# A change to a kernel

A Trainium2 kernel in Tile. Each change is traced through the code before it is run; then its result is given, and at the end why.

## The inputs

From the reference program:

~~~python
D_MODEL = 1024
BATCH = 1
SEQ = 512
DEPTH = 1
MEM_LEN = 256
CHUNK = 128
A_GROUPS = 8
A_WIDTH = D_MODEL
A_GROUP_DIM = A_WIDTH // A_GROUPS
SB_HEADS = 8
SB_HEAD_DIM = D_MODEL // SB_HEADS
SB_WIDTH = SB_HEADS * SB_HEAD_DIM
Q_BLOCK = 128
MEM_HEADS = 4
MEM_HEAD_DIM = 128
MEM_WIDTH = MEM_HEADS * MEM_HEAD_DIM
N_EXPERTS = 64
TOP_K = 8
N_GROUPS = 8
TOPK_GROUPS = 4
EXPERT_HIDDEN = 256
SHARED_HIDDEN = 256
ROUTED_SCALE = 2.5
MOE_BLOCK = 256
LN_EPS = 1e-5
ALPHA = (2 * DEPTH) ** 0.25
BETA = (8 * DEPTH) ** -0.25
IN_WIDTH = 2 * A_WIDTH + 3 * SB_WIDTH + 2 * D_MODEL
kernel_name = "hybrid_gmlp_stickbreak_mem_moe_deepnorm"
_drawn_inputs = setup_inputs
def setup_inputs(seed: int = 0) -> dict:
    key = jax.random.key(seed)
    ks = jax.random.split(key, 32)
    f32 = jnp.float32
    def nrm(k, shape, scale):
        return jax.random.normal(k, shape, f32) * scale
    return {
        "x": nrm(ks[0], (BATCH, SEQ, D_MODEL), 1.0),
        "mem": nrm(ks[1], (BATCH, MEM_LEN, D_MODEL), 1.0),
        "ln_in_g": 1.0 + nrm(ks[2], (D_MODEL,), 0.02),
        "ln_in_b": nrm(ks[3], (D_MODEL,), 0.02),
        "w_in": nrm(ks[4], (DEPTH, D_MODEL, IN_WIDTH), D_MODEL ** -0.5),
        "b_in": nrm(ks[5], (DEPTH, IN_WIDTH), 0.02),
        "ln_v_g": 1.0 + nrm(ks[6], (DEPTH, A_WIDTH), 0.02),
        "ln_v_b": nrm(ks[7], (DEPTH, A_WIDTH), 0.02),
        "w_spatial": nrm(ks[8], (DEPTH, A_GROUPS, CHUNK, CHUNK), CHUNK ** -0.5),
        "b_spatial": 1.0 + nrm(ks[9], (DEPTH, A_GROUPS, CHUNK), 0.02),
        "w_out": nrm(ks[10], (DEPTH, D_MODEL, D_MODEL), BETA * D_MODEL ** -0.5),
        "ln1_g": 1.0 + nrm(ks[11], (DEPTH, D_MODEL), 0.02),
        "ln1_b": nrm(ks[12], (DEPTH, D_MODEL), 0.02),
        "w_mem_q": nrm(ks[13], (DEPTH, D_MODEL, MEM_WIDTH), D_MODEL ** -0.5),
        "w_mem_kv": nrm(ks[14], (DEPTH, D_MODEL, 2 * MEM_WIDTH), D_MODEL ** -0.5),
        "w_mem_o": nrm(ks[15], (DEPTH, MEM_WIDTH, D_MODEL), BETA * MEM_WIDTH ** -0.5),
        "ln2_g": 1.0 + nrm(ks[16], (DEPTH, D_MODEL), 0.02),
        "ln2_b": nrm(ks[17], (DEPTH, D_MODEL), 0.02),
        "w_router": nrm(ks[18], (DEPTH, D_MODEL, N_EXPERTS), D_MODEL ** -0.5),
        "router_bias": nrm(ks[19], (DEPTH, N_EXPERTS), 0.01),
        "w_exp_gate": nrm(ks[20], (DEPTH, N_EXPERTS, D_MODEL, EXPERT_HIDDEN), D_MODEL ** -0.5),
        "w_exp_up": nrm(ks[21], (DEPTH, N_EXPERTS, D_MODEL, EXPERT_HIDDEN), D_MODEL ** -0.5),
        "w_exp_down": nrm(ks[22], (DEPTH, N_EXPERTS, EXPERT_HIDDEN, D_MODEL), BETA * EXPERT_HIDDEN ** -0.5),
        "w_sh_gate": nrm(ks[23], (DEPTH, D_MODEL, SHARED_HIDDEN), D_MODEL ** -0.5),
        "w_sh_up": nrm(ks[24], (DEPTH, D_MODEL, SHARED_HIDDEN), D_MODEL ** -0.5),
        "w_sh_down": nrm(ks[25], (DEPTH, SHARED_HIDDEN, D_MODEL), BETA * SHARED_HIDDEN ** -0.5),
        "ln3_g": 1.0 + nrm(ks[26], (DEPTH, D_MODEL), 0.02),
        "ln3_b": nrm(ks[27], (DEPTH, D_MODEL), 0.02),
    }
def setup_inputs(seed=0):
    import zlib
    import numpy as np
    out = dict(_drawn_inputs(seed))
    spreads = {}
    factors = {'ln_v_g': 3.783, 'ln_v_b': 4.184, 'b_spatial': 4.178, 'ln3_g': 2.801, 'ln3_b': 3.118}
    for name, (base, spread) in spreads.items():
        noise = np.random.default_rng([zlib.crc32(name.encode()), seed]).standard_normal(out[name].shape)
        drawn = base * np.exp(spread * noise) if base else spread * noise
        out[name] = __import__('jax').numpy.asarray(drawn.astype(out[name].dtype))
    for name, factor in factors.items():
        out[name] = (out[name] * factor).astype(out[name].dtype)
    return out
~~~

## The kernel

This version passes the check below.

~~~python
from contextlib import ExitStack
from itertools import chain
import concourse.bass as bass
import concourse.tile as tile
from concourse import mybir
from concourse.masks import make_identity
from concourse._compat import with_exitstack
FT = mybir.dt.float32
FR = mybir.dt.float32r
BF = mybir.dt.bfloat16
I32 = mybir.dt.int32
AF = mybir.ActivationFunctionType
OP = mybir.AluOpType
PSUM = bass.MemoryType.PSUM
DRAM = bass.MemoryType.DRAM
T = 512
D = 1024
KC = 8
NCH = 4
H = 8
MH = 4
ML = 256
NE = 64
EH = 256
ALPHA = 2.0 ** 0.25
EPS = 1e-5
SCALE = 128.0 ** -0.5
NEG = -1e30
@with_exitstack
def decoder_layer(ctx: ExitStack, tc: tile.TileContext, I, out, dbg=None):
    nc = tc.nc
    dbg = dbg or {}
    cp = ctx.enter_context(tc.tile_pool(name="cp", bufs=1))
    wq = ctx.enter_context(tc.tile_pool(name="wq", bufs=4))
    pp = ctx.enter_context(tc.tile_pool(name="pp", bufs=1, space=PSUM))
    dp = ctx.enter_context(tc.tile_pool(name="dp", bufs=1, space=DRAM))
    sm = ctx.enter_context(tc.tile_pool(name="sm", bufs=4))
    wr = ctx.enter_context(tc.tile_pool(name="wr", bufs=2))
    xp_ctx = ctx.enter_context(ExitStack())
    xp = xp_ctx.enter_context(tc.tile_pool(name="xp", bufs=1))
    x2d = dp.tile([T, D], FT, name="x2d")
    accd = dp.tile([T, D], FT, name="accd")
    x2dv = x2d.rearrange("(c t) d -> t c d", t=128)
    accdv = accd.rearrange("(c t) d -> t c d", t=128)
    def accps(i=None):
        return pp.tile([128, 512], FT, name="acc", tag="a", bufs=4)
    def trps():
        return pp.tile([128, 512], FT, name="trp", tag="b", bufs=2)
    def zps():
        return pp.tile([128, 512], FT, name="zp", tag="c", bufs=2)
    idf = cp.tile([128, 128], FT, name="idf")
    make_identity(nc, idf)
    mhalf = cp.tile([128, 1], FT, name="mhalf")
    nc.vector.memset(mhalf, -0.5)
    def bcast(src, n):
        return bass.AP(tensor=src.tensor, offset=src.offset, ap=[[0, 128], [1, n]])
    def split(hi, lo, src):
        nc.scalar.copy(hi, src)
        nc.vector.tensor_sub(lo, src, hi.bitcast(FT))
    def mm3(ps, s, m, start, stop):
        nc.tensor.matmul(ps, s[0], m[0], start=start, stop=False)
        nc.tensor.matmul(ps, s[0], m[1], start=False, stop=False)
        nc.tensor.matmul(ps, s[1], m[0], start=False, stop=stop)
    def wpieces(view, K, N):
        per = min(K, 4096 // N)
        kk = max(1, 1024 // N)
        for k0 in range(0, K, per):
            r = wr.tile([128, per, N], FT, name="wraw", tag="w")
            for k1 in range(0, per, per // 2):
                nc.sync.dma_start(r[:, k1:k1 + per // 2], view[:, k0 + k1:k0 + k1 + per // 2])
            for k1 in range(0, per, kk):
                hi = wq.tile([128, kk, N], FR, name="whi", tag="h")
                lo = wq.tile([128, kk, N], FR, name="wlo", tag="l")
                split(hi, lo, r[:, k1:k1 + kk])
                for j in range(kk):
                    yield k0 + k1 + j, (hi[:, j], lo[:, j])
    def resident(view, K, N):
        return [w for _, w in wpieces(view, K, N)]
    def ln_load(g, b):
        gt = xp.tile([128, D], FT, name="lng", tag="lng")
        bt = xp.tile([128, D], FT, name="lnb", tag="lnb")
        nc.sync.dma_start(gt, bcast(g, D))
        nc.sync.dma_start(bt, bcast(b, D))
        return gt, bt
    def layer_norm(dst, src, gb):
        st = sm.tile([128, 2, 6], FT, name="st", tag="st")
        for j in range(2):
            nc.vector.bn_stats(st[:, j], src[:, j * 512:(j + 1) * 512])
        mv = sm.tile([128, 2], FT, name="mv", tag="mv")
        nc.vector.bn_aggr(mv, st)
        rs = sm.tile([128, 1], FT, name="rs", tag="rs")
        nc.vector.tensor_scalar(rs, mv[:, 1:2], EPS, None, op0=OP.add)
        nc.gpsimd.tensor_tensor(rs, rs, mhalf, op=OP.pow)
        nc.vector.scalar_tensor_tensor(dst, src, mv[:, 0:1], gb[0], op0=OP.subtract, op1=OP.mult)
        nc.vector.scalar_tensor_tensor(dst, dst, rs, gb[1], op0=OP.mult, op1=OP.add)
    xTh = xp.tile([128, KC, T], FR, name="xTh")
    xTl = xp.tile([128, KC, T], FR, name="xTl")
    X = xp.tile([128, NCH, D], FT, name="X")
    def residual(c, n0, ps, sums):
        sl = X[:, c, n0:n0 + 512]
        nc.vector.scalar_tensor_tensor(sl, sl, ALPHA, ps, op0=OP.mult, op1=OP.add,
                                       accum_out=sums[:, c, n0 // 512:n0 // 512 + 1])
    def norm_in(c, gb, junk):
        nm = sm.tile([128, 1], FT, name="nm", tag="nm")
        nc.scalar.activation(junk, X[:, c], AF.Identity, accum_out=nm)
        nc.vector.tensor_scalar(nm, nm, -1.0 / D, None, op0=OP.mult)
        norm_tail(c, nm, gb, junk)
    def residual_norm(c, sums, gb, junk):
        nm = sm.tile([128, 1], FT, name="nm", tag="nm")
        nc.vector.tensor_scalar(nm, sums[:, c, 0:1], sums[:, c, 1:2], -1.0 / D, op0=OP.add, op1=OP.mult)
        norm_tail(c, nm, gb, junk)
    def norm_tail(c, nm, gb, junk):
        sq = sm.tile([128, 1], FT, name="sq", tag="sq")
        nc.scalar.activation(junk, X[:, c], AF.Square, bias=nm, accum_out=sq)
        nc.vector.tensor_scalar(sq, sq, 1.0 / D, EPS, op0=OP.mult, op1=OP.add)
        nc.gpsimd.tensor_tensor(sq, sq, mhalf, op=OP.pow)
        nc.vector.scalar_tensor_tensor(X[:, c], X[:, c], nm, gb[0], op0=OP.add, op1=OP.mult)
        nc.vector.scalar_tensor_tensor(X[:, c], X[:, c], sq, gb[1], op0=OP.mult, op1=OP.add)
    def xs(k, c):
        return xTh[:, k, c * 128:(c + 1) * 128], xTl[:, k, c * 128:(c + 1) * 128]
    def xm(k):
        return xTh[:, k], xTl[:, k]
    def transpose_split(hi, lo, src, c):
        sv = src.rearrange("t (p k) -> t k p", k=KC)
        for k0 in range(0, KC, 4):
            ps = trps().rearrange("p (k t) -> p k t", k=4)
            for k in range(4):
                nc.tensor.transpose(ps[:, k], sv[:, k0 + k], idf)
            sl = (slice(None), slice(k0, k0 + 4), slice(c * 128, (c + 1) * 128))
            split(hi[sl], lo[sl], ps)
    mp_ctx = ctx.enter_context(ExitStack())
    mp = mp_ctx.enter_context(tc.tile_pool(name="mp", bufs=1, side="right"))
    Kf = mp.tile([128, MH, ML], FT, name="Kf")
    Vf = mp.tile([128, 2, 512], FT, name="Vf")
    xv = I["x"][0].rearrange("(c t) d -> t c d", t=128)
    with tc.tile_pool(name="pk", bufs=1) as pk:
        mth = pk.tile([128, KC, ML], FR, name="mth")
        mtl = pk.tile([128, KC, ML], FR, name="mtl")
        mts = []
        w_kv = I["w_mem_kv"][0].rearrange("(p k) n -> p k n", k=KC)
        for c in range(2):
            mt = pk.tile([128, D], FT, name="mt", tag="mt", bufs=2)
            nc.sync.dma_start(mt, I["mem"][0, c * 128:(c + 1) * 128])
            mts.append(mt)
        for c in range(2):
            transpose_split(mth, mtl, mts[c], c)
        wk = wpieces(w_kv[:, :, 0:512], KC, 512)
        w0 = next(wk)
        nc.sync.dma_start(X[:, 0], xv[:, 0])
        gb = ln_load(I["ln_in_g"], I["ln_in_b"])
        junk = pk.tile([128, D], FT, name="junk")
        brow = pk.tile([56, 128], FT, name="brow")
        acc = [accps() for _ in range(MH)]
        for k, w in chain([w0], wk):
            if k == 4:
                for c in range(1, NCH):
                    nc.sync.dma_start(X[:, c], xv[:, c])
                nc.sync.dma_start(brow, I["b_in"][0].rearrange("(j p) -> j p", p=128))
            for j in range(MH):
                js = slice(j * 128, (j + 1) * 128)
                mm3(acc[j][:, 0:ML], (w[0][:, js], w[1][:, js]), (mth[:, k], mtl[:, k]), k == 0, k == KC - 1)
        for j in range(MH):
            nc.scalar.copy(Kf[:, j], acc[j][:, 0:ML])
        bps = zps()
        nc.tensor.transpose(bps[:, 0:56], brow, idf[0:56, 0:56])
        bcol = cp.tile([128, 56], FT, name="bcol")
        nc.vector.tensor_copy(bcol, bps[:, 0:56])
        for c in range(NCH):
            if c % 2 == 0:
                norm_in(c, gb, junk)
            else:
                layer_norm(X[:, c], X[:, c], gb)
            transpose_split(xTh, xTl, X[:, c], c)
        acc = [accps() for _ in range(2)]
        for k, w in wpieces(w_kv[:, :, 512:1024], KC, 512):
            for c in range(2):
                cs = slice(c * 128, (c + 1) * 128)
                mm3(acc[c], (mth[:, k, cs], mtl[:, k, cs]), w, k == 0, k == KC - 1)
        for c in range(2):
            nc.scalar.copy(Vf[:, c], acc[c])
    w_in = I["w_in"][0].rearrange("(p k) n -> p k n", k=KC)
    def proj_tok(view, N, evac):
        acc = [accps() for _ in range(NCH)]
        for k, w in wpieces(view, KC, N):
            for c in range(NCH):
                mm3(acc[c][:, 0:N], xs(k, c), w, k == 0, k == KC - 1)
        for c in range(NCH):
            evac(c, acc[c][:, 0:N])
    def proj_feat(view, N, evac):
        nb = N // 128
        acc = [accps() for _ in range(nb)]
        for k, w in wpieces(view, KC, N):
            for j in range(nb):
                s = (w[0][:, j * 128:(j + 1) * 128], w[1][:, j * 128:(j + 1) * 128])
                mm3(acc[j], s, xm(k), k == 0, k == KC - 1)
        for j in range(nb):
            evac(j, acc[j])
    nmask = cp.tile([128, 128], FT, name="nmask")
    nc.vector.memset(nmask, 0.0)
    nc.gpsimd.affine_select(nmask, nmask, pattern=[[-1, 128]], base=0, channel_multiplier=1,
                            compare_op=OP.is_gt, fill=NEG)
    ones = cp.tile([128, 1], FT, name="ones")
    nc.vector.memset(ones, 1.0)
    yp_ctx = ctx.enter_context(ExitStack())
    yq = yp_ctx.enter_context(tc.tile_pool(name="yq", bufs=1))
    Y = yq.tile([128, H, T], FT, name="Y")
    with tc.tile_pool(name="pb", bufs=1) as pb:
        ATh = pb.tile([128, NCH, T], FR, name="ATh")
        ATl = pb.tile([128, NCH, T], FR, name="ATl")
        nc.vector.memset(ATh[:, 3, 256:384].bitcast(FT), 0.0)
        nc.vector.memset(ATl[:, 3, 256:384].bitcast(FT), 0.0)
        def fm_split(tag, base, dst):
            def evac(j, ps):
                hi = pb.tile([128, T], FR, name=tag + "h", tag=tag + "h", bufs=2)
                lo = pb.tile([128, T], FR, name=tag + "l", tag=tag + "l", bufs=2)
                b = bcol[:, base + j:base + j + 1]
                nc.scalar.activation(hi, ps, AF.Identity, bias=b)
                nc.vector.scalar_tensor_tensor(lo, ps, b, hi.bitcast(FT), op0=OP.add, op1=OP.subtract)
                dst.append((hi, lo))
            return evac
        def attend(h, q, k, v):
            for i in range(NCH):
                n = 128 * (i + 1)
                nn = max(n, 256)
                tq = slice(i * 128, n)
                zp = zps()
                mm3(zp[:, 0:nn], (q[0][:, tq], q[1][:, tq]), (k[0][:, 0:nn], k[1][:, 0:nn]), True, True)
                nc.vector.tensor_tensor(zp[:, tq], zp[:, tq], nmask, op=OP.add)
                be = pb.tile([128, T], FT, name="be", tag="be", bufs=2)
                sy = pb.tile([128, T + 1], FT, name="sy", tag="sy", bufs=1)
                qq = pb.tile([128, T], FT, name="qq", tag="qq", bufs=1)
                nc.scalar.activation(be[:, 0:n], zp[:, 0:n], AF.Sigmoid, scale=SCALE)
                nc.scalar.activation(sy[:, 0:n], zp[:, 0:n], AF.Sigmoid, scale=-SCALE)
                nc.vector.memset(sy[:, n:n + 1], 1.0)
                nc.vector.tensor_tensor_scan(qq[:, 0:n][:, ::-1], sy[:, 1:n + 1][:, ::-1], ones.to_broadcast([128, n]),
                                             1.0, op0=OP.mult, op1=OP.mult)
                nc.vector.tensor_tensor(be[:, 0:n], be[:, 0:n], qq[:, 0:n], op=OP.mult)
                ps = trps().rearrange("p (j t) -> p j t", j=4)
                for j in range(i + 1):
                    nc.tensor.transpose(ps[:, j], be[:, j * 128:(j + 1) * 128], idf)
                split(ATh[:, 0:i + 1, tq], ATl[:, 0:i + 1, tq], ps[:, 0:i + 1])
            yp = zps()
            for j in range(NCH):
                t0 = min(128 * j, 256)
                mm3(yp[:, t0:T], (v[0][:, j], v[1][:, j]), (ATh[:, j, t0:T], ATl[:, j, t0:T]),
                    j == 0, j == NCH - 1)
            nc.vector.tensor_tensor(Y[:, h], Y[:, h], yp, op=OP.mult)
        for hp in range(H // 2):
            c0 = hp * 256
            qs, ks = [], []
            proj_feat(w_in[:, :, 2 * D + c0:2 * D + c0 + 256], 256, fm_split("q", 16 + 2 * hp, qs))
            proj_feat(w_in[:, :, 3 * D + c0:3 * D + c0 + 256], 256, fm_split("k", 24 + 2 * hp, ks))
            vh = pb.tile([128, NCH, 256], FR, name="vh", tag="vh")
            vl = pb.tile([128, NCH, 256], FR, name="vl", tag="vl")
            bvb = pb.tile([128, 256], FT, name="bvb", tag="bvb", bufs=2)
            nc.scalar.dma_start(bvb, bcast(I["b_in"][0, 4 * D + c0:4 * D + c0 + 256], 256))
            def v_evac(c, ps):
                nc.vector.tensor_tensor(ps, ps, bvb, op=OP.add)
                split(vh[:, c], vl[:, c], ps)
            proj_tok(w_in[:, :, 4 * D + c0:4 * D + c0 + 256], 256, v_evac)
            def gate_evac(j, ps):
                h = 2 * hp + j
                nc.scalar.activation(Y[:, h], ps, AF.Sigmoid, bias=bcol[:, 48 + h:49 + h])
            proj_feat(w_in[:, :, 6 * D + c0:6 * D + c0 + 256], 256, gate_evac)
            for j in range(2):
                dl = slice(j * 128, (j + 1) * 128)
                attend(2 * hp + j, qs[j], ks[j], (vh[:, :, dl], vl[:, :, dl]))
    up_ctx = ctx.enter_context(ExitStack())
    up = up_ctx.enter_context(tc.tile_pool(name="up", bufs=1))
    U = up.tile([128, H, T], FT, name="U")
    with tc.tile_pool(name="pa", bufs=1) as pa:
        V = pa.tile([128, NCH, D], FT, name="V")
        bva = pa.tile([128, D], FT, name="bva")
        nc.scalar.dma_start(bva, bcast(I["b_in"][0, D:2 * D], D))
        bsp = pa.tile([128, H, 128], FT, name="bsp")
        nc.scalar.dma_start(bsp.rearrange("p g t -> p (g t)"), bcast(I["b_spatial"][0], D))
        wsp = pa.tile([128, H, 128], FT, name="wsp")
        nc.scalar.dma_start(wsp, I["w_spatial"][0].rearrange("g t s -> t g s"))
        gbv = ln_load(I["ln_v_g"], I["ln_v_b"])
        def v_block(n0):
            def evac(c, ps):
                sl = V[:, c, n0:n0 + 512]
                nc.vector.tensor_tensor(sl, ps, bva[:, n0:n0 + 512], op=OP.add)
                nc.scalar.activation(sl, sl, AF.Gelu)
            proj_tok(w_in[:, :, D + n0:D + n0 + 512], 512, evac)
        def u_block(n0):
            def evac(j, ps):
                h = n0 // 128 + j
                nc.scalar.activation(U[:, h], ps, AF.Gelu, bias=bcol[:, h:h + 1])
            proj_feat(w_in[:, :, n0:n0 + 512], 512, evac)
        v_block(0)
        v_block(512)
        wT = pa.tile([128, H, 128], FT, name="wT")
        for g in range(H):
            nc.gpsimd.affine_select(wsp[:, g], wsp[:, g], pattern=[[-1, 128]], base=0,
                                    channel_multiplier=1, compare_op=OP.is_ge, fill=0.0)
        for g0 in range(0, H, 4):
            ps = trps().rearrange("p (k t) -> p k t", k=4)
            for g in range(4):
                nc.tensor.transpose(ps[:, g], wsp[:, g0 + g], idf)
            nc.vector.tensor_copy(wT[:, g0:g0 + 4], ps)
        for c in range(NCH):
            layer_norm(V[:, c], V[:, c], gbv)
        u_block(0)
        u_block(512)
        for g in range(H):
            ps = zps().rearrange("p (c t) -> p c t", c=NCH)
            for c in range(NCH):
                nc.tensor.matmul(ps[:, c], V[:, c, g * 128:(g + 1) * 128], wT[:, g],
                                 start=True, stop=True)
            tm = pa.tile([128, NCH, 128], FT, name="tm", tag="tm", bufs=2)
            nc.vector.tensor_tensor(tm, ps, bsp[:, g][:, None, :].to_broadcast([128, NCH, 128]), op=OP.add)
            uv = U[:, g].rearrange("p (c t) -> p c t", c=NCH)
            nc.vector.tensor_tensor(uv, uv, tm, op=OP.mult)
    with tc.tile_pool(name="pm", bufs=1) as pm:
        gb1 = ln_load(I["ln1_g"], I["ln1_b"])
        Mh = pm.tile([128, H, T], FR, name="Mh")
        Ml = pm.tile([128, H, T], FR, name="Ml")
        def ga_block(n0):
            def evac(j, ps):
                h = n0 // 128 + j
                sg = pm.tile([128, T], FT, name="sg", tag="sg", bufs=2)
                nc.scalar.activation(sg, ps, AF.Sigmoid, bias=bcol[:, 40 + h:41 + h])
                nc.vector.tensor_tensor(sg, sg, U[:, h], op=OP.mult)
                nc.vector.tensor_tensor(sg, sg, Y[:, h], op=OP.add)
                split(Mh[:, h], Ml[:, h], sg)
                if "mT" in dbg:
                    nc.sync.dma_start(dbg["mT"][h * 128:(h + 1) * 128], sg)
            proj_feat(w_in[:, :, 5 * D + n0:5 * D + n0 + 512], 512, evac)
        ga_block(0)
        ga_block(512)
        w_out = I["w_out"][0].rearrange("(k p) n -> p k n", p=128)
        sums = pm.tile([128, NCH, 2], FT, name="sums")
        junk = pm.tile([128, D], FT, name="junk")
        acc = [accps() for _ in range(NCH)]
        for k, w in wpieces(w_out[:, :, 0:512], KC, 512):
            for c in range(NCH):
                cs = slice(c * 128, (c + 1) * 128)
                mm3(acc[c], (Mh[:, k, cs], Ml[:, k, cs]), w, k == 0, k == KC - 1)
        for c in range(NCH):
            residual(c, 0, acc[c], sums)
        wo = resident(w_out[:, :, 512:1024], KC, 512)
        for c in range(NCH):
            cs = slice(c * 128, (c + 1) * 128)
            ps = accps()
            for k in range(KC):
                mm3(ps, (Mh[:, k, cs], Ml[:, k, cs]), wo[k], k == 0, k == KC - 1)
            residual(c, 512, ps, sums)
            residual_norm(c, sums, gb1, junk)
            transpose_split(xTh, xTl, X[:, c], c)
    up_ctx.close()
    yp_ctx.close()
    if "x1" in dbg:
        nc.sync.dma_start(dbg["x1"].rearrange("(c t) d -> t c d", t=128), X)
    rp_ctx = ctx.enter_context(ExitStack())
    rt = rp_ctx.enter_context(tc.tile_pool(name="rt", bufs=1))
    iota1 = cp.tile([128, 128], FT, name="iota1")
    nc.gpsimd.iota(iota1, pattern=[[1, 128]], base=1, channel_multiplier=0,
                   allow_small_or_imprecise_dtypes=True)
    posm = cp.tile([128, NCH, NE], FT, name="posm")
    PL = 5
    pay = cp.tile([128, NCH, NE, PL], BF, name="pay")
    cnt = cp.tile([128, NE], FT, name="cnt")
    wro = rt.tile([128, KC, NE], FT, name="wro")
    nc.scalar.dma_start(wro, I["w_router"][0].rearrange("(p k) n -> p k n", k=KC))
    rb = rt.tile([128, NE], FT, name="rb")
    nc.scalar.dma_start(rb, bcast(I["router_bias"], NE))
    before = rt.tile([128, 128], BF, name="before")
    nc.vector.memset(before, 1.0)
    nc.gpsimd.affine_select(before, before, pattern=[[1, 128]], base=0, channel_multiplier=-1,
                            compare_op=OP.is_gt, fill=0.0)
    onesb = rt.tile([128, 128], BF, name="onesb")
    nc.vector.memset(onesb, 1.0)
    nc.gpsimd.iota(pay[:, :, :, 0], pattern=[[0, NCH], [0, NE]], base=0, channel_multiplier=1,
                   allow_small_or_imprecise_dtypes=True)
    nc.gpsimd.iota(pay[:, :, :, 1], pattern=[[128, NCH], [0, NE]], base=-1024, channel_multiplier=0,
                   allow_small_or_imprecise_dtypes=True)
    Mb = rt.tile([128, NCH, NE], BF, name="Mb")
    W = rt.tile([128, NCH, NE], FT, name="W")
    G12 = rt.tile([128, NCH, 12], FT, name="G12")
    nc.vector.memset(G12, NEG)
    g8 = rt.tile([128, NCH, 8], FT, name="g8")
    def route(c):
        cs = slice(c * 128, (c + 1) * 128)
        lg = zps()[:, 0:NE]
        for k in range(KC):
            nc.tensor.matmul(lg, xTh[:, k, cs].bitcast(FT), wro[:, k], start=k == 0, stop=False)
            nc.tensor.matmul(lg, xTl[:, k, cs].bitcast(FT), wro[:, k], start=False, stop=k == KC - 1)
        sc = rt.tile([128, NE], FT, name="sc", tag="sc", bufs=2)
        nc.scalar.activation(sc, lg, AF.Sigmoid)
        se = rt.tile([128, NE], FT, name="se", tag="se", bufs=2)
        nc.vector.tensor_tensor(se, sc, rb, op=OP.add)
        m8 = rt.tile([128, 8, 8], FT, name="m8", tag="m8", bufs=2)
        for g in range(8):
            nc.vector.max(m8[:, g], se[:, g * 8:(g + 1) * 8])
        nc.vector.tensor_tensor(G12[:, c, 0:8], m8[:, :, 0], m8[:, :, 1], op=OP.add)
        nc.vector.max(g8[:, c], G12[:, c, 0:8])
        nc.vector.memset(g8[:, c, 4:8], NEG)
        gr = rt.tile([128, 12], FT, name="gr", tag="gr", bufs=2)
        nc.vector.match_replace(gr, g8[:, c], G12[:, c], -NEG)
        gk = rt.tile([128, 8], FT, name="gk", tag="gk", bufs=2)
        nc.vector.tensor_scalar(gk, gr[:, 0:8], -NEG, NEG, op0=OP.is_lt, op1=OP.mult)
        sev = se.rearrange("p (g e) -> p g e", g=8)
        nc.vector.tensor_tensor(sev, sev, gk[:, :, None].to_broadcast([128, 8, 8]), op=OP.add)
        t8 = rt.tile([128, 8], FT, name="t8", tag="t8", bufs=2)
        nc.vector.max(t8, se)
        nc.vector.match_replace(se, t8, se, -NEG)
        nc.vector.tensor_scalar(Mb[:, c], se, -NEG, None, op0=OP.is_ge)
        su = rt.tile([128, 1], FT, name="su2", tag="su2", bufs=2)
        nc.vector.scalar_tensor_tensor(W[:, c], se, -NEG, sc, op0=OP.is_ge, op1=OP.mult, accum_out=su)
        nc.vector.reciprocal(su, su)
        nc.vector.tensor_scalar(W[:, c], W[:, c], su, 2.5, op0=OP.mult, op1=OP.mult)
    with tc.tile_pool(name="pc", bufs=1) as pc:
        gb2 = ln_load(I["ln2_g"], I["ln2_b"])
        KTh = pc.tile([128, MH, ML], FR, name="KTh")
        KTl = pc.tile([128, MH, ML], FR, name="KTl")
        Vh = pc.tile([128, 2, 512], FR, name="Vh")
        Vl = pc.tile([128, 2, 512], FR, name="Vl")
        sums = pc.tile([128, NCH, 2], FT, name="sums")
        junk = pc.tile([128, D], FT, name="junk")
        QTh = pc.tile([128, MH, T], FR, name="QTh")
        QTl = pc.tile([128, MH, T], FR, name="QTl")
        wqm = resident(I["w_mem_q"][0].rearrange("(p k) n -> p k n", k=KC), KC, 512)
        for hf in range(2):
            hs = slice(hf * 256, (hf + 1) * 256)
            for j in range(MH):
                js = slice(j * 128, (j + 1) * 128)
                ps = accps()[:, 0:256]
                for k in range(KC):
                    mm3(ps, (wqm[k][0][:, js], wqm[k][1][:, js]), (xTh[:, k, hs], xTl[:, k, hs]),
                        k == 0, k == KC - 1)
                nc.scalar.activation(QTh[:, j, hs], ps, AF.Copy, scale=-SCALE)
                nc.vector.scalar_tensor_tensor(QTl[:, j, hs], ps, -SCALE, QTh[:, j, hs].bitcast(FT),
                                               op0=OP.mult, op1=OP.subtract)
            if hf == 0:
                split(KTh, KTl, Kf)
                split(Vh, Vl, Vf)
        for hf in range(2):
            hs = slice(hf * 256, (hf + 1) * 256)
            for h in range(MH):
                PTh = pc.tile([128, 2, 256], FR, name="PTh", tag="PTh", bufs=2)
                PTl = pc.tile([128, 2, 256], FR, name="PTl", tag="PTl", bufs=2)
                for c in range(2):
                    cs = slice(hf * 256 + c * 128, hf * 256 + (c + 1) * 128)
                    zp = zps()
                    mm3(zp[:, 0:ML], (QTh[:, h, cs], QTl[:, h, cs]), (KTh[:, h], KTl[:, h]), True, True)
                    mx = sm.tile([128, 1], FT, name="mx", tag="mx")
                    nc.vector.tensor_reduce(out=mx, in_=zp[:, 0:ML], op=OP.min, axis=mybir.AxisListType.X)
                    ex = pc.tile([128, ML], FT, name="ex", tag="ex", bufs=3)
                    su = sm.tile([128, 1], FT, name="su", tag="su")
                    nc.scalar.activation(ex, zp[:, 0:ML], AF.Exp, scale=-1.0, bias=mx, accum_out=su)
                    nc.vector.reciprocal(su, su)
                    nc.vector.tensor_scalar(ex, ex, su, None, op0=OP.mult)
                    ps = trps().rearrange("p (j t) -> p j t", j=4)
                    for j in range(2):
                        nc.tensor.transpose(ps[:, j], ex[:, j * 128:(j + 1) * 128], idf)
                    sl = slice(c * 128, (c + 1) * 128)
                    split(PTh[:, :, sl], PTl[:, :, sl], ps[:, 0:2])
                op = accps()[:, 0:256]
                ds_ = slice(h * 128, (h + 1) * 128)
                for j in range(2):
                    mm3(op, (Vh[:, j, ds_], Vl[:, j, ds_]), (PTh[:, j], PTl[:, j]), j == 0, j == 1)
                split(QTh[:, h, hs], QTl[:, h, hs], op)
        wo = resident(I["w_mem_o"][0].rearrange("(k p) n -> p k n", p=128), MH, D)
        for c in range(NCH):
            cs = slice(c * 128, (c + 1) * 128)
            for n0 in (0, 512):
                ps = accps()
                for k in range(MH):
                    w = (wo[k][0][:, n0:n0 + 512], wo[k][1][:, n0:n0 + 512])
                    mm3(ps, (QTh[:, k, cs], QTl[:, k, cs]), w, k == 0, k == MH - 1)
                residual(c, n0, ps, sums)
            residual_norm(c, sums, gb2, junk)
            nc.scalar.dma_start(x2dv[:, c], X[:, c])
            transpose_split(xTh, xTl, X[:, c], c)
            route(c)
    if "x2" in dbg:
        nc.sync.dma_start(dbg["x2"].rearrange("(c t) d -> t c d", t=128), X)
    if "W" in dbg:
        nc.sync.dma_start(dbg["W"].rearrange("(c t) e -> t c e", t=128), W)
    nc.vector.tensor_copy(pay[:, :, :, 2], W)
    nc.vector.tensor_tensor(W, W, pay[:, :, :, 2], op=OP.subtract)
    nc.vector.tensor_copy(pay[:, :, :, 3], W)
    nc.vector.tensor_tensor(pay[:, :, :, 4], W, pay[:, :, :, 3], op=OP.subtract)
    pps = zps()
    for c in range(NCH):
        o = pps[:, c * NE:(c + 1) * NE]
        nc.tensor.matmul(o, before, Mb[:, c], start=True, stop=c == 0)
        for cc in range(c):
            nc.tensor.matmul(o, onesb, Mb[:, cc], start=False, stop=cc == c - 1)
    nc.vector.scalar_tensor_tensor(posm, pps[:, 0:NCH * NE].rearrange("p (c e) -> p c e", c=NCH), 1.0, Mb,
                                   op0=OP.add, op1=OP.mult)
    cps = zps()
    for c in range(NCH):
        nc.tensor.matmul(cps[:, 0:NE], onesb, Mb[:, c], start=c == 0, stop=c == NCH - 1)
    nc.vector.tensor_copy(cnt, cps[:, 0:NE])
    def shared():
        with tc.tile_pool(name="sh", bufs=1) as sh:
            ssum = sh.tile([128, NCH, 2], FT, name="ssum")
            HTh = sh.tile([128, 2, T], FR, name="HTh")
            HTl = sh.tile([128, 2, T], FR, name="HTl")
            wsg = resident(I["w_sh_gate"][0].rearrange("(p k) n -> p k n", k=KC), KC, EH)
            wsu = resident(I["w_sh_up"][0].rearrange("(p k) n -> p k n", k=KC), KC, EH)
            for hf in range(2):
                hs = slice(hf * 256, (hf + 1) * 256)
                for j in range(2):
                    js = slice(j * 128, (j + 1) * 128)
                    pg, pu = accps()[:, 0:256], accps()[:, 0:256]
                    for w, ps in ((wsg, pg), (wsu, pu)):
                        for k in range(KC):
                            mm3(ps, (w[k][0][:, js], w[k][1][:, js]), (xTh[:, k, hs], xTl[:, k, hs]),
                                k == 0, k == KC - 1)
                    SG = sh.tile([128, 256], FT, name="SG", tag="SG", bufs=2)
                    nc.scalar.activation(SG, pg, AF.Silu)
                    nc.vector.tensor_tensor(SG, SG, pu, op=OP.mult)
                    split(HTh[:, j, hs], HTl[:, j, hs], SG)
            wsd = resident(I["w_sh_down"][0].rearrange("(k p) n -> p k n", p=128), 2, D)
            for c in range(NCH):
                cs = slice(c * 128, (c + 1) * 128)
                for n0 in (0, 512):
                    ps = accps()
                    for k in range(2):
                        w = (wsd[k][0][:, n0:n0 + 512], wsd[k][1][:, n0:n0 + 512])
                        mm3(ps, (HTh[:, k, cs], HTl[:, k, cs]), w, k == 0, k == 1)
                    residual(c, n0, ps, ssum)
                nc.scalar.dma_start(accdv[:, c], X[:, c])
        if "acc" in dbg:
            nc.sync.dma_start(dbg["acc"].rearrange("(c t) d -> t c d", t=128), X)
    mp_ctx.close()
    w2a = ctx.enter_context(tc.tile_pool(name="w2a", bufs=1, side="right"))
    ea = ctx.enter_context(tc.tile_pool(name="ea", bufs=2, side="right"))
    late = []
    xgs = []
    for i in range(4):
        t = ea.tile([128, D], FT, name="xg%d" % i, tag="xg%d" % i, bufs=1)
        nc.gpsimd.memset(t, 0.0)
        xgs.append(t)
    gus = [Slots(w2a, 1, "w"), Slots(wr, 2, "w")]
    dns = [Slots(w2a, 2, "d")]
    nblk = [0]
    def wslot(slots, i, shape):
        i %= sum(x.n for x in slots)
        for x in slots:
            if i < x.n:
                return x.tile(shape)
            i -= x.n
    def gather(idx):
        xg = xgs.pop(0)
        nc.gpsimd.indirect_dma_start(out=xg, out_offset=None, in_=x2d,
                                     in_offset=bass.IndirectOffsetOnAxis(ap=idx, axis=0),
                                     bounds_check=T - 1, oob_is_err=False)
        return xg
    def load(gate_v, up_v, down_v):
        i = nblk[0]
        nblk[0] += 1
        wgu = wslot(gus, i, [128, 2, KC, EH])
        wd = wslot(dns, i, [128, 2, D])
        for t, v in ((wgu[:, 0], gate_v), (wgu[:, 1], up_v), (wd, down_v)):
            nc.sync.dma_start(t, v)
        return wgu, wd
    def block(ws, xg, idx, gate):
        wgu, wd = ws
        xgh = late[0].tile([128, KC, 128], FR, name="xgh", tag="xgh")
        xgl = late[0].tile([128, KC, 128], FR, name="xgl", tag="xgl")
        transpose_split(xgh, xgl, xg, 0)
        xgs.append(xg)
        hp = accps()
        for k0 in range(0, KC, 2):
            hi = wq.tile([128, 2, 2, EH], FR, name="ehi", tag="h")
            lo = wq.tile([128, 2, 2, EH], FR, name="elo", tag="l")
            split(hi, lo, wgu[:, :, k0:k0 + 2].rearrange("p g k n -> p k g n"))
            for j in range(2):
                k = k0 + j
                m = (hi[:, j].rearrange("p g n -> p (g n)"), lo[:, j].rearrange("p g n -> p (g n)"))
                mm3(hp, (xgh[:, k], xgl[:, k]), m, k == 0, k == KC - 1)
        hh = late[0].tile([128, EH], FT, name="hh", tag="hh")
        nc.scalar.activation(hh, hp[:, 0:EH], AF.Silu)
        nc.vector.scalar_tensor_tensor(hh, hp[:, EH:2 * EH], gate, hh, op0=OP.mult, op1=OP.mult)
        hv = hh.rearrange("t (p k) -> t k p", k=2)
        hps = trps().rearrange("p (k t) -> p k t", k=4)
        for k in range(2):
            nc.tensor.transpose(hps[:, k], hv[:, k], idf)
        hth = late[0].tile([128, 2, 128], FR, name="hth", tag="hth")
        htl = late[0].tile([128, 2, 128], FR, name="htl", tag="htl")
        split(hth, htl, hps[:, 0:2])
        yps = [accps(), accps()]
        for k in range(2):
            hi = wq.tile([128, D], FR, name="dhi", tag="h")
            lo = wq.tile([128, D], FR, name="dlo", tag="l")
            split(hi, lo, wd[:, k])
            for j in range(2):
                js = slice(j * 512, (j + 1) * 512)
                mm3(yps[j], (hth[:, k], htl[:, k]), (hi[:, js], lo[:, js]), k == 0, k == 1)
        ys = late[0].tile([128, D], FT, name="ys", tag="ys")
        nc.scalar.copy(ys[:, 0:512], yps[0])
        nc.scalar.copy(ys[:, 512:1024], yps[1])
        nc.gpsimd.indirect_dma_start(out=accd, out_offset=bass.IndirectOffsetOnAxis(ap=idx, axis=0),
                                     in_=ys, in_offset=None, bounds_check=T - 1, oob_is_err=False,
                                     compute_op=OP.add)
    EB = 8
    def finish_lists(lps, n):
        idf_ = ea.tile([128, EB], FT, name="idxf", tag="idxf")
        nc.vector.tensor_copy(idf_[:, 0:n], lps[:, :, 0])
        nc.vector.scalar_tensor_tensor(idf_[:, 0:n], lps[:, :, 1], 1024.0, idf_[:, 0:n], op0=OP.add, op1=OP.add)
        idx = ea.tile([128, EB], I32, name="idx", tag="idx")
        nc.vector.tensor_copy(idx[:, 0:n], idf_[:, 0:n])
        gt = ea.tile([128, EB], FT, name="gt", tag="gt")
        nc.vector.tensor_copy(gt[:, 0:n], lps[:, :, 2])
        nc.vector.tensor_tensor(gt[:, 0:n], gt[:, 0:n], lps[:, :, 3], op=OP.add)
        nc.vector.tensor_tensor(gt[:, 0:n], gt[:, 0:n], lps[:, :, 4], op=OP.add)
        return idx, gt
    def lists(e0, n):
        lps = zps()[:, 0:n * PL].rearrange("p (e j) -> p e j", e=n)
        for e in range(n):
            oh = ea.tile([128, NCH, 128], BF, name="oh", tag="oh", bufs=3)
            for c in range(NCH):
                nc.vector.tensor_scalar(oh[:, c], iota1, posm[:, c, e0 + e:e0 + e + 1], None, op0=OP.is_equal)
            for c in range(NCH):
                nc.tensor.matmul(lps[:, e], oh[:, c], pay[:, c, e0 + e], start=c == 0, stop=c == NCH - 1)
        return finish_lists(lps, n)
    wg_v = I["w_exp_gate"][0].rearrange("e (p k) n -> p e k n", k=KC)
    wu_v = I["w_exp_up"][0].rearrange("e (p k) n -> p e k n", k=KC)
    wd_v = I["w_exp_down"][0].rearrange("e (p k) n -> p e k n", k=2)
    oend = cp.tile([128, NE], FT, name="oend")
    obeg = cp.tile([128, NE], FT, name="obeg")
    eio = cp.tile([128, NE], FT, name="eio")
    jj = cp.tile([128, 1], FT, name="jj")
    novi = cp.tile([1, 1], I32, name="novi")
    def overflow_tables():
        nc.gpsimd.iota(eio, pattern=[[1, NE]], base=0, channel_multiplier=0, allow_small_or_imprecise_dtypes=True)
        nc.vector.tensor_scalar(obeg, cnt, 128.0, None, op0=OP.is_gt)
        for lim in (256.0, 384.0):
            nc.vector.scalar_tensor_tensor(obeg, cnt, lim, obeg, op0=OP.is_gt, op1=OP.add)
        nc.vector.tensor_tensor_scan(oend, obeg, ones.to_broadcast([128, NE]), 0.0, op0=OP.add, op1=OP.mult)
        nc.vector.tensor_tensor(obeg, oend, obeg, op=OP.subtract)
        nc.vector.memset(jj, 0.0)
        nc.vector.tensor_scalar(novi, oend[0:1, NE - 1:NE], 1.0, None, op0=OP.max)
    def overflow_block(op_):
        sel = op_.tile([128, NE], FT, name="sel")
        nc.vector.tensor_scalar(sel, oend, jj, None, op0=OP.is_gt)
        nc.vector.scalar_tensor_tensor(sel, obeg, jj, sel, op0=OP.is_le, op1=OP.mult)
        t1 = op_.tile([128, NE], FT, name="t1")
        base = op_.tile([128, 1], FT, name="base")
        nc.vector.scalar_tensor_tensor(t1, obeg, -1.0, sel, op0=OP.add, op1=OP.mult, accum_out=base)
        nc.vector.scalar_tensor_tensor(base, jj, base, jj, op0=OP.subtract, op1=OP.bypass)
        iob = op_.tile([128, 128], FT, name="iob")
        nc.vector.tensor_scalar(base, base, 128.0, None, op0=OP.mult)
        nc.vector.tensor_scalar(iob, iota1, base, None, op0=OP.add)
        eid = op_.tile([128, 1], FT, name="eid")
        nc.vector.scalar_tensor_tensor(t1, eio, 1.0, sel, op0=OP.mult, op1=OP.mult, accum_out=eid)
        eii = op_.tile([1, 1], I32, name="eii")
        nc.vector.tensor_copy(eii, eid[0:1])
        ps4 = op_.tile([128, NCH], FT, name="ps4")
        ps20 = op_.tile([128, NCH, PL], FT, name="ps20")
        pb20 = op_.tile([128, NCH, PL], BF, name="pb20")
        for c in range(NCH):
            nc.vector.scalar_tensor_tensor(t1, posm[:, c], 1.0, sel, op0=OP.mult, op1=OP.mult,
                                           accum_out=ps4[:, c:c + 1])
            for j in range(PL):
                nc.vector.scalar_tensor_tensor(t1, pay[:, c, :, j], 1.0, sel, op0=OP.mult, op1=OP.mult,
                                               accum_out=ps20[:, c, j:j + 1])
        nc.vector.tensor_copy(pb20, ps20)
        oh = op_.tile([128, NCH, 128], BF, name="oh2")
        lps = zps()[:, 0:PL].rearrange("p (e j) -> p e j", e=1)
        for c in range(NCH):
            nc.vector.tensor_scalar(oh[:, c], iob, ps4[:, c:c + 1], None, op0=OP.is_equal)
            nc.tensor.matmul(lps[:, 0], oh[:, c], pb20[:, c], start=c == 0, stop=c == NCH - 1)
        idx, gt = finish_lists(lps, 1)
        nc.vector.tensor_scalar(jj, jj, 1.0, None, op0=OP.add)
        er = nc.sync.value_load(eii[0:1, 0:1], min_val=0, max_val=NE - 1)
        block(load(wg_v[:, bass.ds(er, 1)], wu_v[:, bass.ds(er, 1)], wd_v[:, bass.ds(er, 1)]),
              gather(idx[:, 0:1]), idx[:, 0:1], gt[:, 0:1])
    AHEAD = 3
    ent = {}
    gx = {}
    def make(e0, n):
        idx, gt = lists(e0, n)
        for e in range(n):
            ent[e0 + e] = (idx[:, e:e + 1], gt[:, e:e + 1])
    make(0, AHEAD)
    for e in range(AHEAD):
        gx[e] = gather(ent[e][0])
    make(AHEAD, EB - AHEAD)
    overflow_tables()
    shared()
    rp_ctx.close()
    xp_ctx.close()
    w2b_ctx = ctx.enter_context(ExitStack())
    w2b = w2b_ctx.enter_context(tc.tile_pool(name="w2b", bufs=1))
    gus.append(Slots(w2b, 1, "w"))
    dns.append(Slots(w2b, 2, "d"))
    ep = w2b_ctx.enter_context(tc.tile_pool(name="ep", bufs=2))
    late.append(ep)
    opl = w2b_ctx.enter_context(tc.tile_pool(name="opl", bufs=1))
    for e in range(NE):
        if e % EB == EB // 2 and e + EB // 2 < NE:
            make(e + EB // 2, EB)
        if e + AHEAD < NE:
            gx[e + AHEAD] = gather(ent[e + AHEAD][0])
        block(load(wg_v[:, e], wu_v[:, e], wd_v[:, e]), gx.pop(e), *ent[e])
        if e == NE - 8:
            overflow_block(opl)
    nov = nc.values_load(novi[0:1, 0:1], min_val=1, max_val=32)
    with tc.For_i(1, nov, 1):
        overflow_block(opl)
    w2b_ctx.close()
    with tc.tile_pool(name="fin", bufs=1) as fin:
        g3 = fin.tile([128, D], FT, name="g3")
        b3 = fin.tile([128, D], FT, name="b3")
        nc.scalar.dma_start(g3, bcast(I["ln3_g"], D))
        nc.scalar.dma_start(b3, bcast(I["ln3_b"], D))
        ov_ = out[0].rearrange("(c t) d -> t c d", t=128)
        for c in range(NCH):
            y = fin.tile([128, D], FT, name="yf", tag="yf", bufs=4)
            nc.sync.dma_start(y, accdv[:, c])
            layer_norm(y, y, (g3, b3))
            nc.scalar.dma_start(ov_[:, c], y)
class Slots:
    def __init__(self, pool, n, tag):
        self.pool, self.n, self.tag = pool, n, tag
    def tile(self, shape):
        return self.pool.tile(shape, FT, name="wraw", tag=self.tag, bufs=self.n)
_INS = ["x", "mem", "ln_in_g", "ln_in_b", "w_in", "b_in", "ln_v_g", "ln_v_b", "w_spatial", "b_spatial",
        "w_out", "ln1_g", "ln1_b", "w_mem_q", "w_mem_kv", "w_mem_o", "ln2_g", "ln2_b",
        "w_router", "router_bias", "w_exp_gate", "w_exp_up", "w_exp_down",
        "w_sh_gate", "w_sh_up", "w_sh_down", "ln3_g", "ln3_b"]
def kernel(**inputs):
    import numpy as np
    import concourse.bacc as bacc
    from concourse.bass_utils import run_bass_kernel_spmd
    nc = bacc.Bacc("TRN2", target_bir_lowering=False, num_devices=1)
    arrays, aps = {}, {}
    for name in _INS:
        a = np.ascontiguousarray(inputs[name])
        arrays["in_%s_dram" % name] = a
        aps[name] = nc.dram_tensor("in_%s_dram" % name, a.shape, mybir.dt.from_np(a.dtype),
                                   kind="ExternalInput").ap()
    out = nc.dram_tensor("out_0_dram", (1, T, D), FT, kind="ExternalOutput").ap()
    with tile.TileContext(nc) as tc:
        decoder_layer(tc, aps, out)
    r = run_bass_kernel_spmd(nc, [arrays], core_ids=[0])
    return r.results[0]["out_0_dram"]
~~~

## The check

Each version is built for the chip and then run in the instruction-level simulator with its race detector on. The run must end, and the outputs must be finite and agree with the reference within bounds. A version can fail by a data race, a semaphore race, a deadlock, NaN or inf, wrong values, a read of memory that it has not written, or a refusal by the build. The simulator fills memory that was never written with NaN and refuses most reads of bytes that still belong to an earlier tile. Tile gives a tile its slot at its first write; tiles of one tag take their slots in the order in which the code first writes them, while other ready work may be reordered; a deadlock over slots is found when the kernel is built. The race detector takes semaphore waits and drains, with what follows from them, as order. Queue order serves between TensorE's matmuls and transposes, except in the row-tile case below; on another engine it does not order a compute instruction's write after an earlier compute instruction's read, whatever the distance. It also counts as data races, when nothing orders them, two engines on one PSUM bank and 32-partition quadrant, reads included; two matmuls from different row tiles of one tiling mode into one bank and quadrant; and two Pool instructions in which different Q7 cores both read or both write the same 16 partitions, the cores being counted from each operand's start partition. A wait on an engine's compute instruction covers its earlier compute instructions. Most reads of SBUF or PSUM bytes last written under another tensor's name are refused, padding included.

## Change 1, to the kernel above

~~~diff
--- before.py
+++ after.py
@@ -558,7 +558,7 @@
         for t, v in ((wgu[:, 0], gate_v), (wgu[:, 1], up_v), (wd, down_v)):
             nc.sync.dma_start(t, v)
         return wgu, wd
-    def block(ws, xg, idx, gate):
+    def block_up(ws, xg):
         wgu, wd = ws
         xgh = late[0].tile([128, KC, 128], FR, name="xgh", tag="xgh")
         xgl = late[0].tile([128, KC, 128], FR, name="xgl", tag="xgl")
@@ -573,6 +573,8 @@
                 k = k0 + j
                 m = (hi[:, j].rearrange("p g n -> p (g n)"), lo[:, j].rearrange("p g n -> p (g n)"))
                 mm3(hp, (xgh[:, k], xgl[:, k]), m, k == 0, k == KC - 1)
+        return hp, wd
+    def block_down(hp, wd, idx, gate):
         hh = late[0].tile([128, EH], FT, name="hh", tag="hh")
         nc.scalar.activation(hh, hp[:, 0:EH], AF.Silu)
         nc.vector.scalar_tensor_tensor(hh, hp[:, EH:2 * EH], gate, hh, op0=OP.mult, op1=OP.mult)
@@ -599,12 +601,12 @@
                                      compute_op=OP.add)
     EB = 8
     def finish_lists(lps, n):
-        idf_ = ea.tile([128, EB], FT, name="idxf", tag="idxf")
+        idf_ = ea.tile([128, EB], FT, name="idxf", tag="idxf", bufs=3)
         nc.vector.tensor_copy(idf_[:, 0:n], lps[:, :, 0])
         nc.vector.scalar_tensor_tensor(idf_[:, 0:n], lps[:, :, 1], 1024.0, idf_[:, 0:n], op0=OP.add, op1=OP.add)
-        idx = ea.tile([128, EB], I32, name="idx", tag="idx")
+        idx = ea.tile([128, EB], I32, name="idx", tag="idx", bufs=3)
         nc.vector.tensor_copy(idx[:, 0:n], idf_[:, 0:n])
-        gt = ea.tile([128, EB], FT, name="gt", tag="gt")
+        gt = ea.tile([128, EB], FT, name="gt", tag="gt", bufs=3)
         nc.vector.tensor_copy(gt[:, 0:n], lps[:, :, 2])
         nc.vector.tensor_tensor(gt[:, 0:n], gt[:, 0:n], lps[:, :, 3], op=OP.add)
         nc.vector.tensor_tensor(gt[:, 0:n], gt[:, 0:n], lps[:, :, 4], op=OP.add)
@@ -668,9 +670,9 @@
         idx, gt = finish_lists(lps, 1)
         nc.vector.tensor_scalar(jj, jj, 1.0, None, op0=OP.add)
         er = nc.sync.value_load(eii[0:1, 0:1], min_val=0, max_val=NE - 1)
-        block(load(wg_v[:, bass.ds(er, 1)], wu_v[:, bass.ds(er, 1)], wd_v[:, bass.ds(er, 1)]),
-              gather(idx[:, 0:1]), idx[:, 0:1], gt[:, 0:1])
-    AHEAD = 3
+        ws = load(wg_v[:, bass.ds(er, 1)], wu_v[:, bass.ds(er, 1)], wd_v[:, bass.ds(er, 1)])
+        return ws, gather(idx[:, 0:1]), idx[:, 0:1], gt[:, 0:1]
+    AHEAD = 4
     ent = {}
     gx = {}
     def make(e0, n):
@@ -687,22 +689,33 @@
     xp_ctx.close()
     w2b_ctx = ctx.enter_context(ExitStack())
     w2b = w2b_ctx.enter_context(tc.tile_pool(name="w2b", bufs=1))
-    gus.append(Slots(w2b, 1, "w"))
     dns.append(Slots(w2b, 2, "d"))
     ep = w2b_ctx.enter_context(tc.tile_pool(name="ep", bufs=2))
     late.append(ep)
     opl = w2b_ctx.enter_context(tc.tile_pool(name="opl", bufs=1))
-    for e in range(NE):
-        if e % EB == EB // 2 and e + EB // 2 < NE:
-            make(e + EB // 2, EB)
-        if e + AHEAD < NE:
-            gx[e + AHEAD] = gather(ent[e + AHEAD][0])
-        block(load(wg_v[:, e], wu_v[:, e], wd_v[:, e]), gx.pop(e), *ent[e])
-        if e == NE - 8:
-            overflow_block(opl)
+    queue = list(range(NE))
+    queue.insert(NE - 8, None)
+    later = None
+    for n, e in enumerate(queue):
+        if e is None:
+            ws, xg, idx, gt = overflow_block(opl)
+        else:
+            if e % EB == EB // 2 and e + EB // 2 < NE:
+                make(e + EB // 2, EB)
+            ws, xg, (idx, gt) = load(wg_v[:, e], wu_v[:, e], wd_v[:, e]), gx.pop(e), ent[e]
+        up = block_up(ws, xg)
+        if n + AHEAD < len(queue):
+            f = queue[n + AHEAD]
+            if f is not None:
+                gx[f] = gather(ent[f][0])
+        if later:
+            block_down(*later)
+        later = (*up, idx, gt)
+    block_down(*later)
     nov = nc.values_load(novi[0:1, 0:1], min_val=1, max_val=32)
     with tc.For_i(1, nov, 1):
-        overflow_block(opl)
+        ws, xg, idx, gt = overflow_block(opl)
+        block_down(*block_up(ws, xg), idx, gt)
     w2b_ctx.close()
     with tc.tile_pool(name="fin", bufs=1) as fin:
         g3 = fin.tile([128, D], FT, name="g3")
~~~

### Trace

1. The hunks, in order.
- `block` becomes `block_up(ws, xg)`: tags `xgh`, `xgl`, `h`, `l`, PSUM tag `b`, and `hp` on PSUM tag `a`.
- `block_up` returns `hp, wd`. `block_down(hp, wd, idx, gate)` takes the rest: `hh`, `hps`, `hth`, `htl`, two `yps` on tag `a`, the `dhi`/`dlo` pairs on tags `h` and `l`, `ys`, and the scatter into `accd`.
- `idxf`, `idx` and `gt` in pool `ea` go from 2 to 3 buffers.
- `overflow_block` returns `ws, xg, idx, gt` instead of calling `block`. `AHEAD` goes from 3 to 4.
- `gus.append(Slots(w2b, 1, "w"))` is removed, so the gate/up ring shrinks from 4 to 3.
- The expert loop runs over `queue`, with the overflow entry as `None`, and each down half is issued one trip late. The `For_i` body runs both halves in turn.

2. The split functions. Does each half have its names? `block_up` uses `wgu`, `xg`, and `wd` only to return it. `block_down` uses `hp`, `wd`, `idx` and `gate`, all parameters. `later = (*up, idx, gt)` gives `(hp, wd, idx, gt)` in that order. `up` was a pool name earlier, but its only pool use, `U = up.tile(...)`, has already run. The loop names `n`, `f` and `e` are not free variables of any helper called later. Closed.

3. Queue contents. `queue.insert(NE - 8, None)` gives entries 0..55, then `None` at index 56, then experts 56..63 at indices 57..64; length 65. The overflow block now precedes expert 56 rather than following it. Its result is added into `accd`, so only the order of addition moves.

4. The `xgs` list. Four tiles exist and four initial gathers empty it. Does any `xgs.pop(0)` meet an empty list?
- Trip 0: `xgs.append(xg)` in `block_up` gives 1, and the gather of 4 gives 0. Each trip to 51 repeats this.
- Trip 52: `queue[56]` is `None`, so no gather; 1 remains.
- Trips 53, 54, 55: append to 2, gather experts 56, 57, 58; 1 remains.
- Trip 56: `overflow_block` gathers, leaving 0; `block_up` appends, and `queue[60]` = 59 is gathered, leaving 0.
- Trip 60: gathers 63. Trips 61 to 64 only append, ending with 4. The `For_i` body pops one and appends one.
No pop fails, and every expert is gathered before its `gx.pop(e)`.

5. Does a gather overwrite an `xg` still being read? The last reads are the transposes in `transpose_split(xgh, xgl, xg, 0)`, traced before the gather that reuses the same tile. Tile records that write after read and makes the DMA wait for the transposes. `block_down` never reads `xg`. Rows skipped for an index of 1024 or more hold earlier data of the same tile, first set by `nc.gpsimd.memset(t, 0.0)`, so no row is unwritten.

6. List availability. `make(0, 4)` and `make(4, 4)` cover 0..7. Trip 0 needs `ent[4]`, present. Trip 4 runs `make(8, 8)` before gathering 8. Trip 12 runs `make(16, 8)` before gathering 16. Trip 52 runs `make(56, 8)`, and 56 is gathered in trip 53. At trip 61 (e = 60) `e + EB // 2 < NE` is false. No key is missing.

7. Lifetime of `idx` and `gt`, three slots. Number the lists: 0 (experts 0..3), 1 (4..7), 2 (8..15, made in trip 4), 3 (16..23, trip 12), ... 7 (48..55, trip 44), 8 (56..63, trip 52), 9 (overflow, trip 56).
- List 3 needs list 0's slot; expert 3's scatter was issued in trip 4.
- List 8 (trip 52) needs list 5's slot (32..39), finished in trip 40.
- List 9 (trip 56) needs list 6's slot (40..47); the down half of 47 was issued in trip 48. List 7 is still needed by the pending down half of 55, and list 8 by 56..63; both keep their slots.
- The list in `For_i` can take 7's slot, since `block_down(*later)` precedes the loop.
Two slots would have put list 9 on list 7's slot before its last scatter was issued; three avoid that.

8. PSUM tag `a`, four banks. First writes go hp0, hp1, y0a, y0b, hp2, y1a, y1b, hp3, and so on. At y0a, hp0 has been read by `nc.scalar.activation(hh, hp[:, 0:EH], ...)` and the multiply, both issued earlier, and hp1 is live. Live tiles are at most hp(n), hp(n+1) and the previous y pair; then hp(n) frees before y(n). In trip n+1, hp(n+1) fits beside hp(n) and y(n-1), four in all. Every holder's last access is earlier in code than the write needing its bank, so following code order never sticks.

9. A bank conflict inside `hp`? ScalarE reads columns 0:256 and VectorE reads 256:512 of the same bank. The vector instruction also takes `hh` as input, which ScalarE wrote, so its wait orders the two reads. Each `hp` and `yps` has its own bank, so the `start` of one group clears no other group's written-bits, as the Trainium skill's page "PSUM — Partial Sum Buffer" says of a bank-wide clear.

10. Tags `b`, `h`, `l` and pool `ep`. The two transposed PSUM tiles of `block_up` and the one of `block_down` are each consumed by the following `split`. The four `ehi`/`elo` pairs of n+1 now precede the two `dhi`/`dlo` pairs of n. Each is finished by its own matmuls, whose accumulator already has a bank by step 8. `xgh` and `xgl` end within `block_up`; `hh` to `ys` live only within `block_down`. No tile of these tags stays live across the split.

11. Weights. Gate/up: `i % 3` gives `w2a`, `wr`, `wr`. Load 3 reuses load 0's slot after `block_up(0)`; load 64 has 64 % 3 = 1. `wr` still has two buffers under `w`, matching `Slots(wr, 2, "w")`. Down: `i % 4` over `w2a` 2 and `w2b` 2. Load 4 (trip 4) needs the slot of `wd` 0, last read in trip 1. Loop load 65 takes `wr` and `w2a`, whose holders have finished. Does anything still ask `w2b` for tag `w`? `gus` no longer names it. Closed.

12. Space during `shared()`, bytes per partition: cp 6496, wq 32768, sm 1024, wr 32768, xp 57344, rt 6528, sh 10272, w2a 32768, ea 19744, where ea grew by 96. The sum is 199712, below the about 208 KiB that the Trainium skill's SBUF page leaves as usable. The expert phase drops 16384. It fits.

13. DRAM. Scatters into `accd` are read-modify-write, and the DMA page of the Trainium skill says nothing holds the bytes in between. `accd` is a pool tile, so Tile orders each accumulating DMA after the preceding one and after the stores in `shared()`. The final loads read `accd` after all of them. Gathers read `x2d` only.

14. The loop. `jj` is still advanced once per overflow call: first for block 0 in trip 56, then per `For_i` trip from 1. Nothing pending crosses the loop's edge, because `block_down(*later)` is emitted before `nov` is loaded.

15. Weighing. No fault was found in bookkeeping, slots, banks or ordering. The riskiest new access is the pending scatter of expert 55 through its `idx` after the overflow list has been written. `idx = ea.tile([128, EB], I32, name="idx", tag="idx", bufs=3)` closes it. The forecast is a pass.

Verdict before the run: it passes the check (chance of passing: 90 in 100).

### Result

The version passed the check.

## Why change 1 passed

A near version deadlocked:

~~~text
DeadlockException: Deadlock detected!
Tile idx_11625 (needed by I-11626, InstTensorCopy from kernel.py::608) is waiting for a slot of tag 'idx' (without tag= or offset=, a tile's tag is its name) of pool 'ea' (bufs=2); all of that tag's slots are held by idx_10249, idx_11155.
Tile wraw_12056 (needed by I-12058, InstDMACopy from kernel.py::559) is waiting for a slot of tag 'w' of pool 'w2a' (bufs=1); all of that tag's slots are held by wraw_11747.
Tile wraw_12057 (needed by I-12060, InstDMACopy from kernel.py::559) is waiting for a slot of tag 'd' of pool 'w2a' (bufs=2); all of that tag's slots are held by wraw_11642, wraw_11748.
[cut]
~~~

From that version to this one:

~~~diff
--- before.py
+++ after.py
@@ -602,10 +602,10 @@
     EB = 8
     def finish_lists(lps, n):
-        idf_ = ea.tile([128, EB], FT, name="idxf", tag="idxf")
+        idf_ = ea.tile([128, EB], FT, name="idxf", tag="idxf", bufs=3)
         nc.vector.tensor_copy(idf_[:, 0:n], lps[:, :, 0])
         nc.vector.scalar_tensor_tensor(idf_[:, 0:n], lps[:, :, 1], 1024.0, idf_[:, 0:n], op0=OP.add, op1=OP.add)
-        idx = ea.tile([128, EB], I32, name="idx", tag="idx")
+        idx = ea.tile([128, EB], I32, name="idx", tag="idx", bufs=3)
         nc.vector.tensor_copy(idx[:, 0:n], idf_[:, 0:n])
-        gt = ea.tile([128, EB], FT, name="gt", tag="gt")
+        gt = ea.tile([128, EB], FT, name="gt", tag="gt", bufs=3)
         nc.vector.tensor_copy(gt[:, 0:n], lps[:, :, 2])
         nc.vector.tensor_tensor(gt[:, 0:n], gt[:, 0:n], lps[:, :, 3], op=OP.add)
~~~

The place most likely to break is trip 56, the queue's `None` entry. `overflow_block(opl)` makes its list through `finish_lists` while two earlier lists are still in use. The down half of expert 55 is pending, and its scatter reads `idx` from the list of 48..55. The list of 56..63, made in trip 52, is needed by all eight of its experts. `block_down(*later)` for expert 55 comes later in the same trip, after the overflow's own gather and `block_up`.

The line that keeps it right is `idx = ea.tile([128, EB], I32, name="idx", tag="idx", bufs=3)`. The overflow list takes the slot of 40..47, whose last scatter was issued in trip 48. The `gt` and `idxf` lines grow in the same way.

The near version has only two slots there. Its message says `idx_11625` waits for a slot of tag `idx` in pool `ea` (bufs=2), both held by `idx_10249` and `idx_11155`. These are likely the lists of 48..55 and 56..63. The waits of `wraw_12056` and `wraw_12057` fit the later load 60, queued behind the stuck overflow. The rule, from the message and the first-write order of a tag, is that a third list cannot be written until an earlier one is released, and here that release waits on the third list itself: the `yps` tiles of expert 55 follow the overflow's `hp` in PSUM tag `a`, and that `hp` needs the gather through the overflow's `idx`. A release later in code is not enough alone, since with two slots the list of 8..15 in trip 4 also waits for the scatter of expert 3 later in that trip, but nothing that scatter waits for needs the new list.

On a chip. No chip run of this version is shown, and a pass in the simulator leaves that open.

The trace in hindsight. Step 7 decided it: it numbers the lists, finds three in use at trip 56, and says two slots would have put the overflow list on the slot of 48..55 before its last scatter. The near run confirms the need for a third slot. Recounted: the `xgs` list, the queue positions, the rings modulo 3 and 4, the four banks of tag `a`, and the 199712 bytes all hold. Steps 5 and 13 rest on Tile's dependency tracking of the gathered tiles and of `accd`, which the printed code does not spell out; the pass settles that doubt for the simulator only. The passing run also settles the doubts of steps 8 and 10 over slots.

To carry over. When a block's second half is delayed by one trip, count the index and gate lists still needed by the pending half and by the blocks to come at the point where an extra list is made, and give the tag that many slots plus one.
